# A change to a kernel

A Trainium2 kernel in raw Bass. Each change is traced through the code before it is run; then its result is given, and at the end why.

## The inputs

From the reference program:

~~~python
D_MODEL = 1024
BATCH = 1
SEQ = 512
DEPTH = 1
N_MIXERS = 4
QBLOCK = 128
NORM_EPS = 1e-6
NEG_BIG = -1e30
F32 = jnp.float32
DA_HEADS = 8
DA_HEAD_DIM = 64
DA_IN_WIDTH = 3 * DA_HEADS * 2 * DA_HEAD_DIM
NSA_HEADS = 16
NSA_KV_GROUPS = 2
NSA_HEAD_DIM = 64
NSA_QBLOCK = 64
CMP_BLOCK = 32
CMP_STRIDE = 16
CMP_HIDDEN = 256
SEL_BLOCK = 64
N_SELECT = 8
WINDOW = 512
NSA_IN_WIDTH = NSA_HEADS * NSA_HEAD_DIM + 6 * NSA_KV_GROUPS * NSA_HEAD_DIM + 3 * NSA_HEADS
GDN_HEADS = 8
GDN_HEAD_DIM = 128
GDN_CHUNK = 64
GDN_IN_WIDTH = 4 * GDN_HEADS * GDN_HEAD_DIM + 2 * GDN_HEADS
CONV_WIDTH = 4
LRU_WIDTH = D_MODEL
LRU_BLOCKS = 4
LRU_C = 8.0
N_GROUPS = 4
EXPERTS_PER_GROUP = 4
N_EXPERTS = N_GROUPS * EXPERTS_PER_GROUP
TOP_K_IN_GROUP = 2
D_EXPERT = 512
CTX_LEN = 256
GRID_W = 64
F_WIDTH = D_MODEL // 2
F_GROUPS = 4
F_GROUP_DIM = F_WIDTH // F_GROUPS
HEAD_DIM = 64
NA_WIDTH = D_MODEL - F_WIDTH
NA_HEADS = NA_WIDTH // HEAD_DIM
MIX_WIDTH = F_WIDTH + NA_WIDTH
WIN_ROWS_MAX = 8
def setup_inputs(seed=0):
    out = dict(first_inputs(seed))
    for name, value in second_inputs(seed + 1).items():
        if name != "x":
            out[name + "_2"] = value
    return out
def setup_inputs(seed=0):
    import zlib
    import numpy as np
    out = dict(_drawn_inputs(seed))
    spreads = {}
    factors = {'norm_ffn': 2.993,
     'da_q_norm': 4.668,
     'da_k_norm': 3.983,
     'da_lambda_q1': 2.874,
     'da_lambda_k2': 7.724,
     'da_subln': 3.412,
     'moe_b_group': 4.564,
     'moe_b_router': 8.0,
     'ctx_2': 2.855,
     'norm_g_2': 7.559,
     'b_ada_2': 3.702,
     'q_norm_g_2': 8.0,
     'k_norm_g_2': 8.0,
     'rel_bias_2': 40.174}
    for name, (base, spread) in spreads.items():
        noise = np.random.default_rng([zlib.crc32(name.encode()), seed]).standard_normal(out[name].shape)
        drawn = base * np.exp(spread * noise) if base else spread * noise
        out[name] = jnp.asarray(drawn.astype(out[name].dtype))
    for name, factor in factors.items():
        out[name] = (out[name] * factor).astype(out[name].dtype)
    return out
~~~

## The kernel

This version passes the check below. Parts that the changes do not touch are left out, as marked.

~~~python
from contextlib import ExitStack
import numpy as np
import concourse.bass as bass
from concourse import mybir
ALU = mybir.AluOpType
ACT = mybir.ActivationFunctionType
AX = mybir.AxisListType
F32 = mybir.dt.float32
I32 = mybir.dt.int32
U32 = mybir.dt.uint32
P = 128
SEQ, D = 512, 1024
TT = SEQ // P
KD = D // P
LAST = SEQ - P
EPS = 1e-6
HEADS, DH = 8, 64
CH = 512
QK_CHUNKS = 4
LAMBDA_INIT = 0.2
BIG = 1e30
GROUPS, PER_GROUP = 4, 4
EXPERTS = GROUPS * PER_GROUP
F = 512
FC = F // P
CAP, SUB = 96, 32
PASSES = 3
QUADS = EXPERTS // 4
SETS = QUADS * PASSES
SPILL = 10
ROWS = (SETS + SPILL) * P
TO_SUB = 1.5 * SUB * 2.0 ** 23
CTX = 256
CT = CTX // P
GRID = 64
ROWS_G = SEQ // GRID
H2 = 8
W2 = 512
QC, KC = 16, 32
KEY_COL = [0, 8, 24, 32]
SHIFT = [16, 8, 8, 0]
MASK = [0, 1, 1, 2]
REL_W = 63
FREQ = SEQ // 2 + 1
PARTS = {"f_in": 0, "f_gate": 1, "q": 2, "k": 3, "v": 4, "na_gate": 5}
SLOTS = 6
W_IN, W_OUT, W_MOE = 0, (6, 9), 10
ADA_CHUNKS = 6
ADA_ROWS_BEHIND = {("q1", 4): 0, ("k0", 1): 1, ("k0", 6): 2, ("k1", 4): 3, ("k1", 6): 4, ("unit", 16): 5}
ADA_SLOT = [4, 5, 1, 1, 2, 1]
UNITS_FIRST = 18
V_STEPS = 16
def unit(j):
    if j < QK_CHUNKS * TT:
        return divmod(j, TT)
    t, c = divmod(j - QK_CHUNKS * TT, 2)
    return QK_CHUNKS + c, t
def kernel_program(nc, A, out):
    with ExitStack() as ctx:
        build(nc, ctx, A, out)
def attention_steps(s):
    todo = []
    pair, second = divmod(s, 2)
    if s == 14:
        todo.append(("oT0", 0))
    if s < V_STEPS:
        todo.append(("v", 3 * pair + second))
    if s == 14:
        todo.append(("oT1", 0))
    if s < TT * HEADS:
        todo.append(("scores", s))
    if s == 10:
        todo.append(("o_first", 0))
    if 1 <= s <= TT * HEADS:
        todo.append(("pd", s - 1))
    if 2 <= s < TT * HEADS + 2:
        todo.append(("pdT", s - 2))
    if 16 <= s < TT * HEADS + 16:
        todo.append(("w_out", s - 16))
    if 3 <= s < TT * HEADS + 3:
        todo.append(("pv", s - 3))
    if s < V_STEPS and second:
        todo.append(("v", 3 * pair + 2))
    for name, at in (("o_raw0", 6), ("o_raw1", 10), ("o_mean", 11), ("o_norm", 12), ("oT0", 14), ("oT1", 14),
                     ("x_add0", 19), ("x_add1", 23)):
        t, rest = divmod(s - at, HEADS)
        if 0 <= t < TT and rest == 0 and (name, t) not in todo:
            todo.append((name, t))
    if s == HEADS * TT + 5:
        todo.append(("ctx", 0))
    if HEADS * TT + 7 <= s < HEADS * TT + 11:
        todo.append(("cxT", s - HEADS * TT - 7))
    if s == HEADS * TT + 6:
        todo.append(("norm2_first", 0))
    if s == HEADS * TT + 8:
        todo.append(("norm2", 0))
    if HEADS * TT + 11 <= s < HEADS * TT + 15:
        todo.append(("xT2", s - HEADS * TT - 11))
    return todo
ATTENTION_STEPS = HEADS * TT + 16
def moe_steps():
    todo = [("x", 0)]
    for q in range(QUADS):
        a, b, c = (PASSES * q + p for p in range(PASSES))
        if q == 0:
            todo += [("gate", a), ("up", a), ("gate", b), ("gate", c), ("picks", 0)]
        else:
            todo += [("gate", a), ("x", c), ("gate", b), ("gate", c), ("up", a)]
        todo += [("up", b), ("hid", a), ("up", c)]
        todo += [("hid", b), ("down", a)]
        if q == 0:
            todo.append(("last_T", 0))
        todo += [("hid", c), ("down", b)]
        if q < QUADS - 1:
            todo.append(("x", c + 1))
        todo.append(("down", c))
        if q < QUADS - 1:
            todo.append(("x", c + 2))
    return todo
def x_set_in(m, s):
    return s + 1 if m == 0 and s < PASSES - 1 else None
SUB_SETS = 4 * SETS
def moe_tile(s, j):
    q, p = divmod(s, PASSES)
    return q, (4 * p + j) // PASSES
FIRST_LOADS = [(0, 0), (1, 0), (0, 1), (0, 2), (0, 3), (1, 1)]
def moe_load(q, m, r):
    return W_MOE + (FIRST_LOADS.index((m, r)) if (q, m, r) < (1, 0, 0) and (m, r) in FIRST_LOADS else 12 * q + 4 * m + r)
PROJ2 = ([("ck", t) for t in range(CT)]
         + [("k", t) for t in range(TT)])
QK2 = PROJ2 + [("q", n) for n in range(4)]
SEVEN = ("q1", "k0", "k1"), ("v", "q", "u", "ng", "fg")
HALF = SEQ // 2
PRODUCTS = [("A11", "B11"), ("A12", "B21"), ("S2", "T2"), ("S1", "T1"), ("S3", "T3"), ("S4", "B22"), ("A22", "T4")]
SUMS_BEHIND = [None, 5, 1, 4, 3, 6, 7]
SUM_OF = {1: ("c11", 3, "c22"), 2: ("c22", 4, "c12"), 3: ("c22", 5, "c21"), 4: ("c21", 4, "c22"),
          5: ("c11", 2, "c11"), 6: ("c12", 6, "c12"), 7: ("c21", 7, "c21")}
Q_BLOCKS = [(1, 1), (0, 0), (0, 1), (1, 0)]
QK_T_BEHIND = {("q1", 2): [3], ("q1", 7): [4], ("k0", 1): [5], ("k0", 2): [6], ("k0", 3): [7], ("k0", 7): [8],
               ("k1", 1): [9], ("k1", 2): [10], ("k1", 3): [11], ("k1", 7): [12], ("unit", 16): [13, 14],
               ("unit", 17): [15]}
HEADS_T_BEHIND = {("v", 2): 5, ("q", 7): 6, ("u", 1): 7, ("u", 2): 8, ("u", 3): 9}
PAIRS = TT * H2 // 2
def last_rows_in(what, t, k):
    return 2 * t + k // 4 if what == "ck" and k % 4 == 3 else None
def x3_tile_in(what, t):
    return t + 1 if what == "k" and t < TT - 1 else None
FOURIER_AT = [0, 1, 3, 4, 6, 8]
OUT_AT = [10, 12, 14]
OUT_LAST = [(0, 3), (3, 5), (5, 8)]
EVEN, ODD = FREQ // 2 + 1, FREQ // 2
def mixer_steps(s):
    todo = []
    if s < PAIRS:
        todo.append(("scores", s))
    if s in FOURIER_AT:
        todo.append(("fourier", FOURIER_AT.index(s)))
    if s in OUT_AT:
        todo.append(("out_f", OUT_AT.index(s)))
    if s >= PAIRS:
        todo.append(("out_last", s - PAIRS))
    if 2 <= s < PAIRS + 2:
        todo.append(("pv", s - 2))
    for name, at in (("diag", 4), ("gate", 5)):
        c, late = divmod(s - at, 4)
        if 0 <= c < TT and late == 0:
            todo.append((name, c))
    if 1 <= s <= PAIRS:
        todo.append(("pT", s - 1))
    if s == PAIRS + 1:
        todo.append(("out_last", 2))
    return todo
MIXER_STEPS = PAIRS + 2
def build(nc, ctx, A, out):
    def sb(name, shape, dt=F32):
        return ctx.enter_context(nc.sbuf_tensor(name, shape, dt))
    def sem(name):
        return ctx.enter_context(nc.semaphore(name))
# ... lines 179 to 184 left out
    s_buf = sb("s_buf", [P, 2, 2, 512])
    pd = sb("pd", [P, 2, 512])
    pT = sb("pT", [P, 2, 512])
    o_sb = sb("o_sb", [P, D])
# ... lines 189 to 204 left out
    half = sb("half", [P, 8])
    q_scale = sb("q_scale", [P, 2 * HEADS])
    den = sb("den", [P, 2, 2])
    nmx = sb("nmx", [P, 2, 2])
# ... lines 209 to 257 left out
    sub_pick = s_buf[:, 1, 1, 0:2 * TT * SUB_SETS].rearrange("p (i s) -> p i s", i=2 * TT)
    slot_pick = pd[:, :, :].rearrange("p a (b n) -> p (a b) n", n=P)
    lam_in = buf_d[:, 2048:2048 + 4 * DH].rearrange("p (n d) -> p n d", n=4)
    lam_pr = buf_d[:, 2304:2304 + 2 * DH].rearrange("p (n d) -> p n d", n=2)
# ... lines 262 to 264 left out
    oT = hT
    qT = buf_c[:, :].rearrange("p (h n) -> p h n", h=HEADS)
    kT = buf_d[:, :].rearrange("p (h n) -> p h n", h=HEADS)
    xs2 = buf_c[:, :].rearrange("p (t d) -> p t d", t=TT)
    xT2 = buf_a[:, :].rearrange("p (k n) -> p k n", k=KD)
# ... lines 270 to 288 left out
    s_sum = buf_a[:, :].rearrange("p (s k n) -> p s k n", s=4, k=KD // 2)
    t_sum = {what: at.rearrange("p (s k n) -> p s k n", s=2, k=KD // 2) for what, at in
             (("v", ring[:, 3, 0:2048]), ("q", buf_d[:, 2048:4096]), ("u", ring[:, 3, 0:2048]),
              ("ng", buf_d[:, 2048:4096]), ("fg", ring[:, 3, 2048:4096]),
# ... lines 293 to 308 left out
    xn_d = nc.dram_tensor("xn_d", (SEQ, D), F32).ap()
    xq_d = nc.dram_tensor("xq_d", (SEQ, D), F32).ap()
    xn_quarters = xq_d.rearrange("t (q c) -> (t q) c", q=4)
    ids_d = nc.dram_tensor("ids_d", (ROWS, 1), I32).ap()
    y_d = nc.dram_tensor("y_d", (ROWS, D), F32).ap()
    v_d = nc.dram_tensor("v_d", (SEQ, W2), F32).ap()
    psum = ctx.enter_context(nc.psum_tensor("psum", [P, 8, 512], F32))
    SC = [psum[:, 0:2, :], psum[:, 2:4, :]]
    TP = [psum[:, 4, :], psum[:, 5, :]]
    MM = [psum[:, 6, :], psum[:, 7, :]]
# ... lines 319 to 323 left out
    def book(c, *key):
        turn[(c, *key)] = count[c]
        count[c] += 1
# ... lines 327 to 330 left out
    def book_behind(*place):
        for j in QK_T_BEHIND.get(place, []):
            book("tp", "qkT", j)
        if place in ADA_ROWS_BEHIND:
            book("tp", "ada_rows", ADA_ROWS_BEHIND[place])
# ... lines 336 to 344 left out
    for i in (16, 17):
        book_behind("unit", i)
    for s in range(ATTENTION_STEPS):
        for name, m in attention_steps(s):
            if name == "scores":
                book("sc", "scores", m)
            elif name == "v" and m % 4 == 0:
                book("mm", "proj", UNITS_FIRST + m // 4)
            elif name == "pdT":
                book("tp", "pdT", m)
            elif name == "pv" and m % 4 == 0:
                book("mm", "o", m // 4)
            elif name in ("oT0", "oT1"):
                book("tp", "oT", 2 * m + int(name[-1]))
            elif name == "w_out" and m % 4 == 0:
                book("mm", "w_out", m // 4)
            elif name == "xT2":
                book("tp", "xT2", 2 * m)
# ... lines 363 to 385 left out
    for i, item in enumerate(PROJ2):
        if item == ("ck", 1):
            book("tp", "x3T", 0)
            book("tp", "x3T", 1)
        if x3_tile_in(*item) is not None:
            for b in range(2):
                book("tp", "x3T", 2 * x3_tile_in(*item) + b)
# ... lines 393 to 400 left out
    for s in range(MIXER_STEPS):
        for name, m in mixer_steps(s):
            if name == "scores":
                book("sc", "scores2", m)
            elif name == "fourier":
# ... lines 406 to 410 left out
            elif name == "pT":
                book("tp", "pT2", 2 * m)
                book("tp", "pT2", 2 * m + 1)
            elif name == "pv" and m % 4 == 0:
                book("mm", "o2", m // 4)
            elif name == "gate":
# ... lines 417 to 424 left out
    def buf(c, n):
        return bufs[c][n % 2]
    x_half = {"A11": x3T[:, 0:4, 0:HALF], "A12": x3T[:, 4:8, 0:HALF], "A21": x3T[:, 0:4, HALF:SEQ],
              "A22": x3T[:, 4:8, HALF:SEQ], **{f"S{n + 1}": s_sum[:, n] for n in range(4)}}
    source = {"ck": "k", "k": "k", "v": "v", "q": "q", "u": "f_in", "ng": "na_gate", "fg": "f_gate"}
    def w_half(what):
        i = SEVEN[0].index(what) + 1 if what in SEVEN[0] else slot_of[source[what]][0]
        w = ring[:, i, :].rearrange("p (k n) -> p k n", k=KD)
        lo, hi = w[:, 0:4, :], w[:, 4:8, :]
        return {"B11": lo[:, :, 0:256], "B12": lo[:, :, 256:512], "B21": hi[:, :, 0:256], "B22": hi[:, :, 256:512],
                "T1": t_sum[what][:, 0], "T2": t_sum[what][:, 1], "T3": lo[:, :, 256:512], "T4": lo[:, :, 0:256]}
    def bank(f, j, step):
        n = 7 * j + step - 1
        b = sc_before % 2 if f else 0
        return [SC[b][:, 0, :], SC[1 - b][:, 0, :], SC[1 - b][:, 1, :], MM[0], MM[1], SC[b][:, 1, :]][n % 6]
    def claim(eng, c, n, more=0):
        if n >= 2:
            eng.wait_ge(free[c][n % 2], more + n // 2)
    def filled(eng, c, n, more=0):
        eng.wait_ge(full[c][n % 2], more + (n // 2 + 1))
    def drained(eng, c, n, more=0):
        eng.wait_ge(free[c][n % 2], more + (n // 2 + 1))
    def fill(ins, c, n):
        ins.then_inc(full[c][n % 2], 1)
    def drain(ins, c, n):
        ins.then_inc(free[c][n % 2], 1)
# ... lines 451 to 526 left out
    def spill_count(eng):
        eng.wait_ge(spill_ready, 1)
        return eng.value_load(spill_i[0:1, SPILL:SPILL + 1], min_val=0, max_val=SPILL)
    block = ctx.enter_context(nc.Block())
    @block.sync
    def _(sp):
        def load(i, src, k=KD):
            dst = ring[:, i % SLOTS, :].rearrange("p (k n) -> p k n", k=k)
            sp.dma_start(dst, src).then_inc(w_landed[i % SLOTS], 16)
# ... lines 536 to 544 left out
        def load_ada(c):
            sp.dma_start(ring[:, ADA_SLOT[c], :].rearrange("p (k n) -> p k n", k=KD),
                         w_ada[:, :, c * 512:(c + 1) * 512]).then_inc(ada_landed[c], 16)
# ... lines 548 to 551 left out
        with nc.allow_non_contiguous_dma(reason="small vectors laid along partitions"):
# ... lines 553 to 561 left out
            sp.dma_start(chan[:], A["chan"]).then_inc(second_loaded, 16)
        w_out = A["da_w_out"][0].rearrange("(k p) n -> p k n", p=P)
        with nc.allow_non_contiguous_dma(reason="small vectors laid along partitions"):
            sp.dma_start(gain2[:], A["norm_ffn"][0].rearrange("(p k) -> p k", p=P)).then_inc(late_loaded, 16)
# ... lines 566 to 585 left out
        for c in range(2):
            load(W_OUT[c], w_out[:, :, c * CH:(c + 1) * CH])
        def matrix(m, e):
            name = ("moe_w_gate", "moe_w_up", "moe_w_down")[m]
            src = A[name][0, e] if isinstance(e, int) else A[name][0, bass.ds(e, 1)].rearrange("a r n -> (a r) n")
            return src.rearrange("(p k) n -> p k n", p=P)
        def used(q, m, r):
            n = PASSES * q + min(r, PASSES - 1)
            if m == 2:
                filled(sp, "sc", turn["sc", "down", n])
            else:
                filled(sp, "mm", turn["mm", ("gate", "up")[m], n])
# ... lines 598 to 602 left out
        for i in [0, 1, 4, 2, 5, 3, *range(SLOTS, len(order))]:
            q, m, r = order[i]
            if i == 2:
                filled(sp, "sc", turn["sc", "scores", TT * HEADS - 1])
                for t in range(CT):
                    sp.dma_start(cx[:, t, :], A["ctx_2"][0, t * P:(t + 1) * P, :]).then_inc(ctx_loaded[t], 16)
# ... lines 609 to 620 left out
            elif i in (2, 5):
                filled(sp, "mm", turn["mm", "w_out", 2 * TT - (2 if i == 2 else 1)])
            else:
                used(*order[i - SLOTS])
# ... lines 625 to 636 left out
        def load2(name, src, k=KD, n=512):
            i, _ = slot_of[name]
            sp.dma_start(ring[:, i, 0:k * n].rearrange("p (k n) -> p k n", k=k), src).then_inc(w_landed[i], 16)
# ... lines 640 to 689 left out
    def _(pe):
        mm, transpose = nc.tensor.matmul, nc.tensor.transpose
        def landed(i, more=0):
            others = 1 if i >= SLOTS and i % SLOTS in (1, 2) else 0
            pe.wait_ge(w_landed[i % SLOTS], more * 16 + 16 * (i // SLOTS + 1 - others))
        def slot(i, k=KD):
            return ring[:, i % SLOTS, :].rearrange("p (k n) -> p k n", k=k)
        def transposes(n, blocks):
            for g, block_in in enumerate(blocks):
                last = transpose(buf("tp", n)[:, g * P:(g + 1) * P], block_in, ident[:])
            fill(last, "tp", n)
        def h_transposes(t):
            pe.wait_ge(x_loaded[t], 16)
            for b in range(2):
                n = turn["tp", "hT", 2 * t + b]
                claim(pe, "tp", n)
                transposes(n, [x[:, t, k * P:(k + 1) * P] for k in range(4 * b, 4 * b + 4)])
        pe.wait_ge(pool_consts, 1)
        h_transposes(0)
        def qk_transposes(j):
            if j < TT:
                drained(pe, "mm", turn["mm", "proj", j])
            else:
                pe.wait_ge(qk_scaled, j - TT + 1)
            n = turn["tp", "qkT", j]
            claim(pe, "tp", n)
            transposes(n, [pd[:, j % 2, g * P:(g + 1) * P] for g in range(4)])
        def work_behind(*place):
            for j in QK_T_BEHIND.get(place, []):
# ... lines 719 to 732 left out
        def seven_products(f, j):
            what = SEVEN[f][j]
            w = w_half(what)
            for step, (left, right) in enumerate(PRODUCTS, 1):
                before, b_step = divmod(7 * j + step - 1 - 6, 7)
                if before >= 0 and b_step == 0:
                    pe.wait_ge(p1_copied[f], before + 1)
# ... lines 740 to 771 left out
        for i in (0, 1, 2, 3, 16, 17):
# ... lines 773 to 799 left out
            work_behind("unit", i)
        for s in range(ATTENTION_STEPS):
            for name, m in attention_steps(s):
                t, h = divmod(m, HEADS)
                if name == "v":
                    j, piece = UNITS_FIRST + m // 4, m % 4
# ... lines 806 to 812 left out
                    if piece == 3:
                        fill(last, "mm", n)
                elif name == "scores":
                    n = turn["sc", "scores", m]
                    if m == 0:
                        drained(pe, "tp", turn["tp", "qkT", QK_CHUNKS * TT - 2])
# ... lines 819 to 826 left out
                    fill(last, "sc", n)
                elif name == "pdT":
                    n = turn["tp", "pdT", m]
                    pe.wait_ge(pd_ready, m + 1)
                    claim(pe, "tp", n)
                    transposes(n, [pd[:, m % 2, g * P:(g + 1) * P] for g in range(t + 1)])
                elif name == "pv":
                    n = turn["mm", "o", m // 4]
                    if h == 0:
                        drained(pe, "mm", turn["mm", "proj", QK_CHUNKS * TT + 2 * t])
                        drained(pe, "mm", turn["mm", "proj", QK_CHUNKS * TT + 2 * t + 1])
                    if m % 4 == 0:
                        claim(pe, "mm", n)
                    drained(pe, "tp", turn["tp", "pdT", m])
                    for g in range(t + 1):
                        last = mm(buf("mm", n)[:, (h % 4) * P:(h % 4 + 1) * P], pT[:, m % 2, g * P:(g + 1) * P],
                                  v[:, g, h * P:(h + 1) * P], start=(g == 0), stop=(g == t))
                    if m % 4 == 3:
                        fill(last, "mm", n)
                elif name in ("oT0", "oT1"):
                    t, b = m, int(name[-1])
                    pe.wait_ge(o_norm_ready, t + 1)
                    n = turn["tp", "oT", 2 * t + b]
                    claim(pe, "tp", n)
                    transposes(n, [o_sb[:, g * P:(g + 1) * P] for g in range(4 * b, 4 * b + 4)])
                elif name == "w_out":
                    t, c, piece = m // 8, m // 4 % 2, m % 4
                    n = turn["mm", "w_out", m // 4]
                    if piece == 0:
                        claim(pe, "mm", n)
# ... lines 857 to 877 left out
        def cv_products(lo, hi):
# ... lines 879 to 884 left out
            for piece in range(lo, hi):
                t, k = divmod(piece, KD)
                last = mm(buf("sc", n)[:, t, :], cxT[:, k, t * P:(t + 1) * P], ring[:, 1, k * 512:(k + 1) * 512],
                          start=(k == 0), stop=(k == KD - 1))
# ... lines 889 to 948 left out
        def hid_transposes(s):
            drained(pe, "mm", turn["mm", "up", s])
            n = turn["tp", "hid", s]
            claim(pe, "tp", n)
            transposes(n, [hid[:, s % 2, g * P:(g + 1) * P] for g in range(FC)])
# ... lines 954 to 1018 left out
        def chunk2(name, k=KD, n=512):
            i, landings = slot_of[name]
            pe.wait_ge(w_landed[i], landings)
            return ring[:, i, 0:k * n].rearrange("p (k n) -> p k n", k=k)
        def x3_transposes(t):
            pe.wait_ge(xs3_ready, t + 1)
            for b in range(2):
                n = turn["tp", "x3T", 2 * t + b]
                claim(pe, "tp", n)
                transposes(n, [xs3[:, t, k * P:(k + 1) * P] for k in range(4 * b, 4 * b + 4)])
        def last_rows(t):
            n = turn["sc", "last", t]
            claim(pe, "sc", n)
            if t == 0:
                drained(pe, "mm", turn["mm", "last_T"])
                drained(pe, "sc", turn["sc", "down", SETS - 1])
            for c in range(2):
                last = mm(buf("sc", n)[:, c, :], last_pick[:, t * P:(t + 1) * P],
                          y_last[:, c * 512:(c + 1) * 512], start=True, stop=True)
            fill(last, "sc", n)
        for i, (what, t) in enumerate(PROJ2):
# ... lines 1040 to 1042 left out
            for k in range(KD):
# ... lines 1044 to 1047 left out
                last = mm(buf("mm", n), left, w[:, k, :], start=(k == 0), stop=(k == KD - 1))
                if k == 5 and x3_tile_in(what, t) is not None:
                    x3_transposes(x3_tile_in(what, t))
                if (what, t, k) == ("ck", 1, 3):
                    x3_transposes(0)
                if last_rows_in(what, t, k) is not None:
                    last_rows(last_rows_in(what, t, k))
            fill(last, "mm", n)
            if i >= 1 and PROJ2[i - 1] in QK2:
# ... lines 1057 to 1059 left out
                claim(pe, "tp", n)
                transposes(n, [pd[:, j % 2, g * P:(g + 1) * P] for g in range(4)])
        def heads_T(j):
            if j < len(PROJ2):
                drained(pe, "mm", turn["mm", *QK2[j]])
            else:
                pe.wait_ge(q_scaled, j - len(PROJ2) + 1)
            n = turn["tp", "qkT2", j]
            claim(pe, "tp", n)
            transposes(n, [pd[:, j % 2, g * P:(g + 1) * P] for g in range(4)])
        for j, what in enumerate(SEVEN[1]):
            chunk2(source[what])
# ... lines 1072 to 1074 left out
            seven_products(1, j)
        def out_products(n, t, first):
            claim(pe, "sc", n)
            for a in range(2):
                w = gated_chunk(a)
                for k in range(first, first + 4):
                    last = mm(buf("sc", n)[:, a, :], mixT[:, k, t * P:(t + 1) * P], w[:, k, :],
                              start=(k == first), stop=(k == first + 3))
                if a == 0 and first == 4:
                    last.then_inc(out_half, 1)
            fill(last, "sc", n)
        def out_last(piece):
            n, t = turn["sc", "out_f", TT - 1], TT - 1
            if piece == 0:
                claim(pe, "sc", n)
            for i in range(*OUT_LAST[piece]):
                a, k = divmod(i, 4)
                last = mm(buf("sc", n)[:, a, :], mixT[:, k, t * P:(t + 1) * P], gated_chunk(a)[:, k, :],
                          start=(k == 0), stop=(k == 3))
            if piece == 2:
                fill(last, "sc", n)
        def gated_chunk(a):
            i, _ = slot_of[f"w_out{a}"]
            pe.wait_ge(w_out_gated, KD * (a + 1))
            return ring[:, i, :].rearrange("p (k n) -> p k n", k=KD)
        drained(pe, "tp", turn["tp", "qkT2", len(QK2) - 2])
        drained(pe, "tp", turn["tp", "qkT2", len(QK2) - 1])
        for s in range(MIXER_STEPS):
            for name, m in mixer_steps(s):
                c, g = divmod(m, 4)
                if name == "scores":
                    n = turn["sc", "scores2", m]
                    claim(pe, "sc", n)
# ... lines 1108 to 1153 left out
                elif name == "pT":
                    drained(pe, "sc", turn["sc", "scores2", m])
                    for hh in range(2):
                        n = turn["tp", "pT2", 2 * m + hh]
                        claim(pe, "tp", n)
                        transposes(n, [s_buf[:, m % 2, hh, b * P:(b + 1) * P] for b in range(4)])
                elif name == "pv":
                    n = turn["mm", "o2", c]
                    if m == 0:
# ... lines 1163 to 1191 left out
    def _(act):
        S = nc.scalar
# ... lines 1194 to 1202 left out
        def v_copy(i):
            c, t = unit(i)
            n = turn["mm", "proj", i]
            filled(act, "mm", n)
            drain(S.copy(v[:, t, (c - QK_CHUNKS) * CH:(c - QK_CHUNKS + 1) * CH], buf("mm", n)), "mm", n)
        def qk_copy(j):
# ... lines 1209 to 1213 left out
            if j == 12:
                act.wait_ge(lam_sum, 1)
            c, m = divmod(j, 4)
            dst, g = (qT, 0) if c < 2 else (kT, 1)
            if c == 0:
# ... lines 1219 to 1226 left out
        def copies_behind(*place):
            for j in QK_T_BEHIND.get(place, []):
                qk_copy(j)
        def first_squares(j, src):
            if j >= 2:
                act.wait_ge(qk_ms_ready, j - 1)
            if j < TT:
                act.wait_ge(rstd_ready, j + 1)
                ins = S.activation(pT[:, j % 2, :], src, ACT.Square, scale=rstd[:, j:j + 1])
            else:
                ins = S.activation(pT[:, j % 2, :], src, ACT.Square)
            ins.then_inc(sq_ready, 1)
# ... lines 1239 to 1270 left out
        def norm2_squares(t):
            for c in range(2):
                drained(act, "mm", turn["mm", "w_out", 2 * t + c])
            S.activation(xs2[:, t, :], x[:, t, :], ACT.Square, accum_out=ssq[:, 4 + t:5 + t]).then_inc(ssq_ready, 1)
        act.wait_ge(lam_sum, 1)
        S.activation(lam[:, 2:4], lam[:, 0:2], ACT.Exp).then_inc(lam_exp, 1)
        for s in range(ATTENTION_STEPS):
            for name, m in attention_steps(s):
                t, h = divmod(m, HEADS)
                if name == "v" and m % 4 == 3:
                    v_copy(UNITS_FIRST + m // 4)
                elif name == "scores":
                    drained(act, "sc", turn["sc", "scores", m])
                    for c in range(2):
                        sc = s_buf[:, m % 2, c, 0:(t + 1) * P]
                        last = S.activation(sc, sc, ACT.Exp, bias=nmx[:, m % 2, c:c + 1], scale=-1.0,
                                            accum_out=den[:, m % 2, c:c + 1])
                    last.then_inc(exp_ready, 1)
                elif name == "pdT":
                    n = turn["tp", "pdT", m]
                    filled(act, "tp", n)
                    drain(S.copy(pT[:, m % 2, 0:(t + 1) * P], buf("tp", n)[:, 0:(t + 1) * P]), "tp", n)
                elif name == "o_raw1":
                    drained(act, "mm", turn["mm", "o", 2 * m + 1])
                    S.activation(oT[:, :, m * P:(m + 1) * P], o_sb[:].rearrange("p (h e) -> p h e", h=HEADS),
                                 ACT.Square).then_inc(o_sq_ready, 1)
                elif name in ("oT0", "oT1"):
                    t, b = m, int(name[-1])
                    act.wait_ge(gains_scaled, 2)
# ... lines 1300 to 1345 left out
        def y_copy(s):
            n = turn["sc", "down", s]
            filled(act, "sc", n)
            if s == SETS - 1:
                drain(S.copy(y_last.rearrange("p (m n) -> p m n", m=2), buf("sc", n)), "sc", n)
                return
            if s >= 2:
                act.wait_ge(y_stored[s % 2], 16 * (s // 2))
            drain(S.copy(y_sb[:, s % 2, :].rearrange("p (m n) -> p m n", m=2), buf("sc", n)), "sc", n)
            drained(act, "sc", n)
            act.dma_start(y_d[s * P:(s + 1) * P, :], y_sb[:, s % 2, :]).then_inc(y_stored[s % 2], 16)
# ... lines 1357 to 1394 left out
        def qk_squares(j):
            n = turn["mm", *QK2[j]]
            filled(act, "mm", n)
            if j >= 2:
                act.wait_ge(qk_ms_ready, qk_from + j - 1)
            S.activation(pT[:, j % 2, :], buf("mm", n), ACT.Square).then_inc(sq_ready, 1)
        def norm3_squares(t):
            act.wait_ge(x2_ready, t + 1)
            if t >= 1:
                act.wait_ge(ssq_ready, 8 + t)
            S.activation(s_buf[:, 0].rearrange("p a n -> p (a n)"), x[:, t, :], ACT.Square,
                         accum_out=ssq[:, t:t + 1]).then_inc(ssq_ready, 1)
        def x3_scaled(t):
            n = turn["tp", "x3T", 2 * t]
            filled(act, "tp", n)
            for k in range(4):
                last = S.activation(x3T[:, k, t * P:(t + 1) * P], buf("tp", n)[:, k * P:(k + 1) * P], ACT.Identity,
                                    bias=mod_sh[:, 0, k:k + 1], scale=mod_g[:, 0, k:k + 1])
            drain(last, "tp", n)
        def block_squares(j, src):
            act.wait_ge(qk_ms_ready, qk_from + j - 1)
            S.activation(pT[:, j % 2, :], src, ACT.Square).then_inc(sq_ready, 1)
# ... lines 1417 to 1433 left out
        for i, (what, t) in enumerate(PROJ2):
# ... lines 1435 to 1437 left out
            if (what, t) == ("ck", 1):
                x3_scaled(0)
            if x3_tile_in(what, t) is not None:
                x3_scaled(x3_tile_in(what, t))
            qk_squares(QK2.index((what, t)))
            if i >= 1:
                heads_T(i - 1)
        def summed(n):
            act.wait_ge(sum_done[1], 7 * j + n)
        def silu(n, dst, src):
            th, ch = Q_BLOCKS[n]
            rows = dst[:, 2 * ch:2 * ch + 2, th * HALF:(th + 1) * HALF]
            S.activation(rows, src.rearrange("p (f n) -> p f n", f=2), ACT.Silu).then_inc(gate_done, 1)
# ... lines 1451 to 1486 left out
        for s in range(MIXER_STEPS):
            for name, m in mixer_steps(s):
                if name == "scores":
                    n = turn["sc", "scores2", m]
                    act.wait_ge(neg_max, m + 1)
# ... lines 1492 to 1513 left out
    def _(dve):
        V = nc.vector
        links = [0]
        def link(ins):
            links[0] += 1
            ins.then_inc(dve_done, 1)
            dve.wait_ge(dve_done, links[0])
        def norm1(t):
            dve.wait_ge(ssq_ready, t + 1)
            V.tensor_scalar(ms[:, t:t + 1], ssq[:, t:t + 1], 1.0 / D, EPS, ALU.mult, ALU.add).then_inc(ms_ready, 1)
        def h_copies(t):
            for b in range(2):
                n = turn["tp", "hT", 2 * t + b]
                filled(dve, "tp", n)
                drain(V.tensor_tensor(hT[:, 4 * b:4 * b + 4, t * P:(t + 1) * P],
                                      buf("tp", n).rearrange("p (k n) -> p k n", k=4),
                                      gain1[:, 4 * b:4 * b + 4].unsqueeze(2).to_broadcast([P, 4, P]), ALU.mult), "tp", n)
# ... lines 1531 to 1554 left out
        def ada_sums(*place):
            if place in ada_in:
                ada_out(ada_in[place])
        def first_lambda():
            dve.wait_ge(late_loaded, 10 * 16)
            link(V.tensor_tensor(lam_pr[:], lam_in[:, 0:2, :], lam_in[:, 2:4, :], ALU.mult))
            V.tensor_reduce(lam[:, 0:2], lam_pr[:], AX.X, ALU.add).then_inc(lam_sum, 1)
# ... lines 1562 to 1576 left out
        def row_sum(f, n):
            left, right, op = {1: ("A21", "A22", ALU.add), 2: ("S1", "A11", ALU.subtract),
                               3: ("A11", "A21", ALU.subtract), 4: ("A12", "S2", ALU.subtract)}[n]
            if n == 1 and f == 0:
                dve.wait_ge(h_scaled, TT)
            elif n == 1:
                drained(dve, "tp", turn["tp", "x3T", 2 * (TT - 1)])
                drained(dve, "tp", turn["tp", "x3T", 2 * (TT - 1) + 1])
            elif n in (2, 4):
                dve.wait_ge(s_ready[f], 1 if n == 2 else 2)
            V.tensor_tensor(x_half[f"S{n}"], x_half[left], x_half[right], op).then_inc(s_ready[f], 1)
        two = lambda ap: ap.rearrange("p (t n) -> p t n", t=2)
        def block_sum(f, j, n, dst=None):
            left, step, out = SUM_OF[n]
            dve.wait_ge(product_done[f], 7 * j + step)
            if n == 1:
                dve.wait_ge(p1_copied[f], j + 1)
            elif n in (2, 4):
                dve.wait_ge(sum_done[f], 7 * j + n - 1)
            V.tensor_tensor(two(part[out]) if dst is None else dst, two(part[left]), two(bank(f, j, step)),
                            ALU.add).then_inc(sum_done[f], 1)
        def first_mean(j):
# ... lines 1599 to 1601 left out
            if j < 2 * TT:
                if j == 0:
                    dve.wait_ge(q_scale_ready, 1)
                sums, means = qk_st[:, b, 0, :], qk_st[:, b, 1, :]
                scales = q_scale[:, 0:HEADS]
                if j >= TT:
                    ch = Q_BLOCKS[j % 4][1]
                    sums, means = (ap.rearrange("p (a g) -> p a g", a=2) for ap in (sums, means))
                    scales = q_scale[:, HEADS + 4 * ch:HEADS + 4 * ch + 4].unsqueeze(1).to_broadcast([P, 2, 4])
                V.scalar_tensor_tensor(out=means, in0=sums, scalar=DH * EPS, in1=scales,
                                       op0=ALU.add, op1=ALU.mult).then_inc(qk_ms_ready, 1)
            else:
                V.tensor_scalar(qk_st[:, b, 1, :], qk_st[:, b, 0, :], 1.0 / DH, EPS, ALU.mult, ALU.add).then_inc(qk_ms_ready, 1)
        def first_scale(j, src):
            b = j % 2
            dve.wait_ge(qk_rstd_ready, j + 1)
            if j >= 2:
                filled(dve, "tp", turn["tp", "qkT", j - 2])
            dst = pd[:, b, :].rearrange("p (g d) -> p g d", d=DH)
            factor = qk_st[:, b, 2, :].unsqueeze(2).to_broadcast([P, 8, DH])
            src = src.rearrange("p (g d) -> p g d", d=DH)
# ... lines 1623 to 1628 left out
        def scale_rows(t):
            filled(dve, "mm", turn["mm", "proj", t])
            dve.wait_ge(rstd_row_ready, 1)
            rows = hT[:, :, t * P:(t + 1) * P]
            V.tensor_tensor(rows, rows, bank(0, 0, 6)[:, t * P:(t + 1) * P].unsqueeze(1).to_broadcast([P, KD, P]),
                            ALU.mult).then_inc(h_scaled, 1)
# ... lines 1635 to 1662 left out
        for j in range(3):
            at = 4 * j + 4
            half_sum(0, j, 4)
            if j == 0:
# ... lines 1667 to 1681 left out
            block_sum(0, j, 5)
            first_mean(at)
            block_sum(0, j, 6)
            ada_sums(SEVEN[0][j], 6)
            first_scale(at, part["c22"])
            first_mean(at + 1)
            if j == 1:
                first_lambda()
            first_scale(at + 1, part["c11"])
            first_mean(at + 2)
            block_sum(0, j, 7)
            first_scale(at + 2, part["c12"])
            ada_sums(SEVEN[0][j], 7)
            first_mean(at + 3)
            first_scale(at + 3, part["c21"])
        ada_out(ADA_CHUNKS - 1)
        dve.wait_ge(ada_added, 4)
# ... lines 1699 to 1715 left out
        def norm2(tiles):
            for t in tiles:
                dve.wait_ge(ssq_ready, 4 + t + 1)
                V.tensor_scalar(ms[:, 4 + t:5 + t], ssq[:, 4 + t:5 + t], 1.0 / D, EPS, ALU.mult, ALU.add).then_inc(ms_ready, 1)
            for t in tiles:
                dve.wait_ge(rstd_ready, 4 + t + 1)
                V.tensor_scalar(xs2[:, t, :].rearrange("p (k q) -> p q k", k=KD),
                                x[:, t, :].rearrange("p (q k) -> p q k", k=KD),
                                rstd[:, 4 + t:5 + t], None, ALU.mult).then_inc(xs2_ready, 1)
        for s in range(ATTENTION_STEPS):
            for name, m in attention_steps(s):
                t, h = divmod(m, HEADS)
                b = m % 2
                w = (t + 1) * P
                if name == "scores":
                    n = turn["sc", "scores", m]
                    filled(dve, "sc", n)
                    if m >= 2:
# ... lines 1734 to 1738 left out
                    drain(last, "sc", n)
                elif name == "pd":
                    dve.wait_ge(exp_ready, m + 1)
                    V.reciprocal(rden[:, t % 2, h:h + 1], den[:, b, 0:1])
# ... lines 1743 to 1745 left out
                    if m >= 2:
                        filled(dve, "tp", turn["tp", "pdT", m - 2])
                    V.scalar_tensor_tensor(out=pd[:, b, 0:w], in0=s_buf[:, b, 1, 0:w], scalar=ratio[:, b, 1:2],
                                           in1=s_buf[:, b, 0, 0:w], op0=ALU.mult, op1=ALU.add).then_inc(pd_ready, 1)
                elif name in ("o_raw0", "o_raw1", "o_first"):
                    if (name, m) == ("o_raw1", 0):
                        continue
                    t, g = m, 0 if name == "o_raw0" else 1
                    if t > 0 and g == 0:
                        filled(dve, "tp", turn["tp", "oT", 2 * t - 1])
                    n = turn["mm", "o", 2 * t + g]
                    filled(dve, "mm", n)
                    drain(V.tensor_tensor(o_sb[:, g * 512:(g + 1) * 512].rearrange("p (h e) -> p h e", h=4),
                                          buf("mm", n).rearrange("p (h e) -> p h e", h=4),
                                          rden[:, t % 2, 4 * g:4 * g + 4].unsqueeze(2).to_broadcast([P, 4, P]),
                                          ALU.mult), "mm", n)
                elif name == "o_mean":
                    dve.wait_ge(o_sq_ready, m + 1)
                    link(V.tensor_reduce(o_st[:, 0, :], oT[:, :, m * P:(m + 1) * P], AX.X, ALU.add))
                    V.tensor_scalar(o_st[:, 1, :], o_st[:, 0, :], 1.0 / P, EPS, ALU.mult, ALU.add).then_inc(o_ms_ready, 1)
                elif name == "o_norm":
                    dve.wait_ge(o_rstd_ready, m + 1)
                    o3 = o_sb[:].rearrange("p (h e) -> p h e", h=HEADS)
                    V.tensor_tensor(o3, o3, o_st[:, 2, :].unsqueeze(2).to_broadcast([P, HEADS, P]),
                                    ALU.mult).then_inc(o_norm_ready, 1)
                elif name in ("x_add0", "x_add1"):
                    c = int(name[-1])
                    n = turn["mm", "w_out", 2 * m + c]
                    filled(dve, "mm", n)
                    xt = x[:, m, c * CH:(c + 1) * CH]
# ... lines 1776 to 1799 left out
        def wide(ap, k):
            return ap.unsqueeze(2).to_broadcast([P, TT, k])
        n = turn["mm", "router"]
        filled(dve, "mm", n)
# ... lines 1804 to 1807 left out
        def first_of_max(out_ap, values, top, k=4):
            link(V.tensor_tensor(r_b[:], values, wide(top, k), ALU.is_equal))
            link(V.tensor_tensor(r_c[:], r_b[:], prio[:].unsqueeze(1).to_broadcast([P, TT, k]), ALU.mult))
            link(V.tensor_reduce(r_m[:, 5, :], r_c[:], AX.X, ALU.max))
            link(V.tensor_tensor(out_ap, r_c[:], wide(r_m[:, 5, :], k), ALU.is_equal))
# ... lines 1813 to 1858 left out
        for i in range(2 * TT):
            c, t = divmod(i, TT)
            V.tensor_scalar(slot_pick[:, i, :].rearrange("p (q n) -> p q n", q=4),
                            slots_iota[:, 0:SUB].unsqueeze(1).to_broadcast([P, 4, SUB]), slot_f[:, i:i + 1],
# ... lines 1863 to 1874 left out
        before = s_buf[:, 0, 0, 0:SPILL * EXPERTS].rearrange("p (o e) -> p o e", o=SPILL)
# ... lines 1876 to 1894 left out
        def last_picks():
            link(V.tensor_scalar(slot_f[:], at_row, -1.0, float((SETS - 1) * P), ALU.mult, ALU.add))
            for i in range(2 * TT):
                c, t = i % 2, i // 2
                j = c * TT + t
                V.tensor_scalar(slot_pick[:, j, :], slots_iota, slot_f[:, j:j + 1], weight[:, c, t:t + 1],
                                ALU.is_equal, ALU.mult).then_inc(last_ready, 1)
        def x_turn(s):
            if s == 0:
# ... lines 1904 to 1910 left out
                dve.sem_inc(x_turned, 1)
                return
            dve.wait_ge(xg_ready[s % 2], 64 * ((s + 1) // 2))
            if s >= 4:
# ... lines 1915 to 1920 left out
        def by_row(ap):
            return ap.rearrange("p (q k) -> p q k", k=FC)
        for name, s in moe_steps():
            if name == "x":
                x_turn(s)
            elif name == "gate" and x_set_in(0, s) is not None:
                x_turn(x_set_in(0, s))
            elif name == "picks":
# ... lines 1929 to 1951 left out
        def add_gathered(t, ranks=(0, 1)):
            for c in ranks:
                dve.wait_ge(yg_ready[(2 * t + c) % 4], 16 * ((2 * t + c) // 4 + 1))
                link(V.scalar_tensor_tensor(out=x[:, t, :], in0=yg[(2 * t + c) % 4], scalar=weight[:, c, t:t + 1],
                                            in1=x[:, t, :], op0=ALU.mult, op1=ALU.add))
            if ranks[-1] == 1:
                dve.sem_inc(yg_used, 1)
        def add_last(t):
            n = turn["sc", "last", t]
            filled(dve, "sc", n)
            xt = x[:, t, :].rearrange("p (c n) -> p c n", c=2)
            drain(V.tensor_tensor(xt, xt, buf("sc", n), ALU.add), "sc", n)
            drained(dve, "sc", n)
            dve.sem_inc(x2_ready, 1)
        qk_from = QK_CHUNKS * TT
        def norm3_mean(t):
            dve.wait_ge(ssq_ready, 8 + t + 1)
            V.tensor_scalar(ms[:, t:t + 1], ssq[:, t:t + 1], 1.0 / D, EPS, ALU.mult, ALU.add).then_inc(ms_ready, 1)
        def norm3(t):
            dve.wait_ge(rstd_ready, 8 + t + 1)
            V.tensor_scalar(xs3[:, t, :], x[:, t, :], rstd[:, t:t + 1], None, ALU.mult).then_inc(xs3_ready, 1)
        def x3_scaled(t):
            n = turn["tp", "x3T", 2 * t + 1]
            filled(dve, "tp", n)
            for k in range(4, KD):
                last = V.tensor_scalar(x3T[:, k, t * P:(t + 1) * P], buf("tp", n)[:, (k - 4) * P:(k - 3) * P],
                                       mod_g[:, 0, k:k + 1], mod_sh[:, 0, k:k + 1], ALU.mult, ALU.add)
            drain(last, "tp", n)
        def qk_mean(j):
            b = j % 2
            dve.wait_ge(sq_ready, qk_from + j + 1)
            link(V.tensor_reduce(qk_st[:, b, 0, :], pT[:, b, :].rearrange("p (g d) -> p g d", d=DH), AX.X, ALU.add))
            V.tensor_scalar(qk_st[:, b, 1, :], qk_st[:, b, 0, :], 1.0 / DH, EPS, ALU.mult, ALU.add).then_inc(qk_ms_ready, 1)
        def qk_scale(j, src):
            b = j % 2
            dve.wait_ge(qk_rstd_ready, qk_from + j + 1)
            if j >= 2:
                filled(dve, "tp", turn["tp", "qkT2", j - 2])
            return V.tensor_tensor(pd[:, b, :].rearrange("p (g d) -> p g d", d=DH),
                                   src.rearrange("p (g d) -> p g d", d=DH),
                                   qk_st[:, b, 2, :].unsqueeze(2).to_broadcast([P, 8, DH]), ALU.mult)
        def qk_scale_unit(j):
            n = turn["mm", *QK2[j]]
            filled(dve, "mm", n)
            drain(qk_scale(j, buf("mm", n)), "mm", n)
# ... lines 1997 to 2091 left out
        def mirrored(m, n):
            y = yT[:, 2 * (m - 2):2 * (m - 2) + 2, :]
            even, odd = buf("sc", n)[:, :, 0:EVEN], buf("sc", n)[:, :, 256:384]
            sin_even = sin_part[:, 2 * (m - 2):2 * (m - 2) + 2, 1:128]
            sin_odd = sin_part[:, 2 * (m - 2):2 * (m - 2) + 2, 256:384]
            filled(dve, "sc", n)
            dve.wait_ge(sin_ready, m - 1)
            V.tensor_copy(y[:, :, 0:257:256], even[:, :, 0:EVEN:EVEN - 1])
            V.tensor_tensor(y[:, :, 2:255:2], even[:, :, 1:128], sin_even, ALU.add)
            V.tensor_tensor(y[:, :, 258:511:2], even[:, :, 1:128][:, :, ::-1], sin_even[:, :, ::-1], ALU.subtract)
            V.tensor_tensor(y[:, :, 1:256:2], odd, sin_odd, ALU.add)
            drain(V.tensor_tensor(y[:, :, 257:512:2], odd[:, :, ::-1], sin_odd[:, :, ::-1], ALU.subtract), "sc", n)
        def add_out_f(n, t):
            filled(dve, "sc", n)
            xt = x[:, t, :].rearrange("p (a n) -> p a n", a=2)
            drain(V.tensor_tensor(xt, xt, buf("sc", n), ALU.add), "sc", n)
            drained(dve, "sc", n)
        def add_out(n, t, a):
            if a == 0:
                dve.wait_ge(out_half, t + 1)
            else:
                filled(dve, "sc", n)
            xt = x[:, t, a * CH:(a + 1) * CH]
            ins = V.tensor_tensor(xt, xt, buf("sc", n)[:, a, :], ALU.add)
            if a == 0:
                ins.then_inc(out_ready, 1)
                dve.wait_ge(out_ready, t + 1)
            else:
                drain(ins, "sc", n)
        for s in range(MIXER_STEPS):
            for name, m in mixer_steps(s):
                c, g = divmod(m, 4)
                if name == "scores":
                    n = turn["sc", "scores2", m]
                    filled(dve, "sc", n)
# ... lines 2127 to 2169 left out
    def _(pool):
        G = nc.gpsimd
        links = [0]
        def link(ins):
            links[0] += 1
            ins.then_inc(pool_done, 1)
            pool.wait_ge(pool_done, links[0])
        link(G.memset(half[:], -0.5))
        link(G.memset(ones[:], 1.0))
        G.affine_select(out=ident[:], in_=ones[:], compare_op=ALU.is_equal, fill=0.0, base=0,
                        pattern=[[1, P]], channel_multiplier=-1).then_inc(pool_consts, 1)
        for h in range(HEADS):
            last = G.memset(q_scale[:, 2 * h:2 * h + 2], 4.0 ** -(h + 1) / DH)
        last.then_inc(q_scale_ready, 1)
        def power(dst, src, width, signal):
            G.tensor_tensor(dst, src, half[:, 0:width], ALU.pow).then_inc(signal, 1)
        def norm1_power(t):
            pool.wait_ge(ms_ready, t + 1)
            power(rstd[:, t:t + 1], ms[:, t:t + 1], 1, rstd_ready)
# ... lines 2189 to 2220 left out
        def norm2_power(t):
            pool.wait_ge(ms_ready, TT + t + 1)
            power(rstd[:, 4 + t:5 + t], ms[:, 4 + t:5 + t], 1, rstd_ready)
# ... lines 2224 to 2270 left out
        def gather_rows(t):
            if t >= 2:
                pool.wait_ge(yg_used, t - 1)
            for c in range(2):
                i = 2 * t + c
                pool.indirect_dma_start(out=yg[i % 4], out_offset=None, in_=y_d,
                                        in_offset=bass.IndirectOffsetOnAxis(ap=row_i[:, c, t:t + 1], axis=0)
                                        ).then_inc(yg_ready[i % 4], 16)
        def norm3_power(t):
            pool.wait_ge(ms_ready, 8 + t + 1)
            power(rstd[:, t:t + 1], ms[:, t:t + 1], 1, rstd_ready)
        def qk_power(j):
            pool.wait_ge(qk_ms_ready, QK_CHUNKS * TT + j + 1)
            power(qk_st[:, j % 2, 2, :], qk_st[:, j % 2, 1, :], 8, qk_rstd_ready)
# ... lines 2285 to 2293 left out
        def bias_table(i):
            shift = (16, 8, 0)[i]
            G.tensor_tensor(bias[i].rearrange("p (h r n) -> p r h n", h=H2, r=ROWS_G),
                            mask[:, i, :].unsqueeze(1).unsqueeze(1).to_broadcast([P, ROWS_G, H2, KC]),
                            rel[:, :, :, shift:shift + KC], ALU.subtract).then_inc(bias_ready, 1)
# ... lines 2299 to 2325 left out
_NAMES = ["x", "norm_mix", "norm_ffn", "da_w_in", "da_q_norm", "da_k_norm", "da_lambda_q1", "da_lambda_k1",
# ... lines 2327 to 2340 left out
        first = np.clip(q - QC // 2, 0, GRID - QC)[:, None]
# ... lines 2342 to 2344 left out
def kernel(**inputs):
# ... lines 2346 to 2351 left out
    for name in _NAMES:
        a = _np.ascontiguousarray(inputs[name])
        arrays[f"in_{name}"] = a
        A[name] = nc.dram_tensor(f"in_{name}", a.shape, _mybir.dt.from_np(a.dtype), kind="ExternalInput").ap()
# ... lines 2356 to 2358 left out
    for name, a in {"rel_pad": rel_pad, **_shape_constants()}.items():
        arrays[f"in_{name}"] = a
        A[name] = nc.dram_tensor(f"in_{name}", a.shape, _mybir.dt.from_np(a.dtype), kind="ExternalInput").ap()
    out = nc.dram_tensor("out_0", (1, SEQ, D), F32, kind="ExternalOutput").ap()
# ... lines 2363 to 2366 left out
~~~

## The check

Each version is built for the chip and then run in the instruction-level simulator with its race detector on. The run must end, and the outputs must be finite and agree with the reference within bounds. A version can fail by a data race, a semaphore race, a deadlock, NaN or inf, wrong values, a read of memory that it has not written, or a refusal by the build. The simulator fills memory that was never written with NaN and refuses most reads of bytes that still belong to an earlier tile.

## Change 1, to the kernel above

~~~diff
--- before.py
+++ after.py
@@ -58,33 +58,51 @@
 def kernel_program(nc, A, out):
     with ExitStack() as ctx:
         build(nc, ctx, A, out)
-def attention_steps(s):
+def attention_steps(i):
+    first, second = 2 * i, 2 * i + 1
     todo = []
-    pair, second = divmod(s, 2)
-    if s == 14:
+    if first == 14:
         todo.append(("oT0", 0))
-    if s < V_STEPS:
-        todo.append(("v", 3 * pair + second))
-    if s == 14:
+    if first < V_STEPS:
+        todo.append(("v", 3 * i))
+    if first == 14:
         todo.append(("oT1", 0))
-    if s < TT * HEADS:
-        todo.append(("scores", s))
-    if s == 10:
+    if first < V_STEPS:
+        todo.append(("v", 3 * i + 1))
+    if first == 10:
         todo.append(("o_first", 0))
-    if 1 <= s <= TT * HEADS:
-        todo.append(("pd", s - 1))
-    if 2 <= s < TT * HEADS + 2:
-        todo.append(("pdT", s - 2))
-    if 16 <= s < TT * HEADS + 16:
-        todo.append(("w_out", s - 16))
-    if 3 <= s < TT * HEADS + 3:
-        todo.append(("pv", s - 3))
-    if s < V_STEPS and second:
-        todo.append(("v", 3 * pair + 2))
-    for name, at in (("o_raw0", 6), ("o_raw1", 10), ("o_mean", 11), ("o_norm", 12), ("oT0", 14), ("oT1", 14),
-                     ("x_add0", 19), ("x_add1", 23)):
+    for s in (first, second):
+        if s < TT * HEADS:
+            todo.append(("scores", s))
+    for s in (first, second):
+        if s < TT * HEADS:
+            todo.append(("pd", s))
+    for s in (first, second):
+        if 2 <= s < TT * HEADS + 2:
+            todo.append(("pdT", s - 2))
+    t, rest = divmod(first - 14, HEADS)
+    if 1 <= t < TT and rest == 0:
+        todo += [("oT0", t), ("oT1", t)]
+    if first < V_STEPS:
+        todo.append(("v", 3 * i + 2))
+    for s in (first, second):
+        if 16 <= s < TT * HEADS + 16:
+            todo.append(("w_out", s - 16))
+        if s < TT * HEADS + 2:
+            continue
+        todo += tail_steps(s)
+    for s in (first, second):
+        if 2 <= s < TT * HEADS + 2:
+            todo.append(("pv", s - 2))
+    for s in (first, second):
+        if s < TT * HEADS + 2:
+            todo += tail_steps(s)
+    return todo
+def tail_steps(s):
+    todo = []
+    for name, at in (("o_raw0", 6), ("o_raw1", 10), ("o_mean", 11), ("o_norm", 12), ("x_add0", 19), ("x_add1", 23)):
         t, rest = divmod(s - at, HEADS)
-        if 0 <= t < TT and rest == 0 and (name, t) not in todo:
+        if 0 <= t < TT and rest == 0:
             todo.append((name, t))
     if s == HEADS * TT + 5:
         todo.append(("ctx", 0))
@@ -97,7 +115,7 @@
     if HEADS * TT + 11 <= s < HEADS * TT + 15:
         todo.append(("xT2", s - HEADS * TT - 11))
     return todo
-ATTENTION_STEPS = HEADS * TT + 16
+ATTENTION_STEPS = HEADS * TT // 2 + 8
 def moe_steps():
     todo = [("x", 0)]
     for q in range(QUADS):
~~~

### Trace

1. Hunks.
 - `attention_steps(i)` now emits heads `first=2i` and `second=2i+1` together: v 3i, 3i+1; scores; pd; pdT s-2; oT; v 3i+2; w_out; pv s-2; tails. It touches the turns of `sc`, `tp`, `mm` and reuse of `s_buf`, `pd`, `pT`, `nmx`, `den`, `rden`, `o_sb`, `oT`.
 - pd moves from s-1 to s, pv from s-3 to s-2. oT for t>=1 moves ahead of w_out.
 - `tail_steps(s)` holds o_raw, o_mean, o_norm, x_add, ctx, cxT, norm2 and xT2. It runs before pv for s>=34 and after pv below that.
 - `ATTENTION_STEPS` becomes 24. No shape or allocation changes.

2. Coverage. i=0..23 gives s=0..47, as 48 steps did. v: i=0..7 gives pieces 0..23, six units 18..23. scores and pd: i=0..15. pdT and pv: s=2..33, i=1..16, m=0..31. w_out: s=16..47, m=0..31. oT: first=14, 22, 30, 38 gives t=0..3; t=0 comes from the top lines and `1 <= t` excludes a duplicate. The last x_add1 is s=47. For s=32,33 the `continue` skips the early tail and the last loop supplies it. Nothing is lost or doubled.

3. `mm` turns in list order: u18(i0), u19(i1), o0(i1), u20(i2), o1(i3), u21(i4), u22(i5), o2(i5), u23(i6), o3(i7), w0(i8), o4(i9), w1(i10), o5(i11), w2(i12), o6(i13), w3(i14), o7(i15), w4(i16), w5(i18), w6(i20), w7(i22). Claiming one needs the one two places earlier drained. Could that wait be circular?
 - o0 needs u18: piece 3 is the first v of i1, and ACT copies it there.
 - u20 is piece 8, after pdT in i2. u19 fills with piece 7, earlier in i2.
 - o1 at pv 4 (i3) needs o0: pv 3 filled it in i2, and o_raw0 (s=6) drains it in i3 waiting only for that fill.
 - u21 needs u20: piece 11 in i3.
 - u22 is piece 16, at the head of i5, and needs o1, filled by pv 7 in i4. `o_first` stands before scores in i5, so DVE drains o1 without needing any PE work of i5. Had it stayed behind scores 10, PE would stop at v 16 and DVE at scores 10; the list order closes this.
 - o2 needs u21 (piece 15, first in i5). u23 (piece 20, i6) needs u22 (piece 19, earlier in i6).
 - o3 (i7) needs o2: filled by pv 11 in i6, drained by o_raw0 t=1 (s=14). That waits for `oT` 1, which PE issues at the head of i7, before pv 12.

4. Later `mm` trips. w0 needs u23 (piece 23, i7). o4 at i9 needs o3: pv 15 in i8, o_raw1 s=18 in i9. w1 at i10 needs w0: piece 3 in i9, x_add0 s=19 in i9. o5 at i11 needs o4: pv 19 in i10, o_raw0 s=22. o7 at i15 needs o6: pv 27 in i14, o_raw0 s=30. At the end, w5 at i18 needs o7: pv 31 in i16, o_raw1 s=34 in i17. w6 at i20 needs w4: piece 19 and x_add0 s=35, both in i17, with w_out 19 listed before tail 35. No cycle. Two simultaneously open groups always sit on adjacent turns, hence different banks, so neither start flag clears the other's written-bits.

5. Scores and pd. PE issues scores 2i and 2i+1 before pdT 2i-2. Does DVE need those pdTs to drain the scores? DVE does scores 2i, 2i+1 first; its lines 1734 to 1738 are left out, but every pd through 2i-1 was issued in step i-1, at least as far along as before. The sc claims need drains 2i-2 and 2i-1 from step i-1. Then pd 2i waits `filled(... "pdT", m - 2)`, which PE issues right after the scores, waiting for `pd_ready` 2i-1 and its `tp` claim. ACT exp 2i waits the DVE drain, not pd. The chain runs forward.

6. `pT` is the tightest reuse. ACT writes `pT[:, m % 2]` in pdT m after only `filled(act, "tp", n)`. Can pv m-2 still be reading it? In step i PE issues pdT 2i-2, 2i-1, then pv 2i-2, 2i-1. pdT 2i and 2i+1 belong to step i+1, behind both pvs. The Trainium skill's TensorE page says matmuls start and complete in program order, so that fill implies pv m-2 finished. The write is covered. pv itself waits `drained(pe, "tp", pdT m)`, now in the same step; ACT supplies it from a copy needing only PE work issued earlier.

7. `pd` has the `filled` wait for m>=2. For m=0,1 the old DVE order was also scores 0, scores 1, pd 0, so pd 0 keeps its predecessors; pd 1 formerly had scores 2 before it. Is it still free of the QK transposes? Scores 0 waits drained qkT 14. That wait alone leaves qkT 15, read from pd[1]. In PE order qkT 15 is behind `("unit", 17)`, before the attention loop, so scores 1's fill implies that transpose completed. Closed.

8. `s_buf`, `nmx`, `den`: exp m reuses half b after DVE's scores m, which follows pd m-2 on one queue. `rden[:, t % 2]`: o_raw1 of t is in i=4t+5, while pd of t+2 starts in i=4t+8. `rden` heads 4..7 are written by i=4t+3. Closed.

9. `o_sb` and `oT`. `oT` aliases `hT`. ACT's square for t=0 writes tile 0 in i5, while units 18 up read tiles 1..3; tile 3's last piece is i7 and its square is s=34. oT t waits `o_norm_ready`: s=12, 20, 28, 36 are i6, 10, 14, 18, each before oT at i7, 11, 15, 19. The `o_sb` overwrite by the next o_raw0 keeps its oT wait. o0 and o1 share a parity, as do each tile's two groups, so the ACT wait covers both halves.

10. `tp` order: i11 gives pdT 20, 21, oT 2, 3; ACT walks the same list and drains in it. Each tile's oT is two turns long, so pdT 22 and 23 claim after ACT's drains of oT 2 and 3. At i7 both oT precede scores on both engines.

11. Tail. norm2_first s=38 follows x_add1 t=1 (s=31), norm2 s=40 follows x_add1 t=2 (s=39). `filled(sp, "sc", scores 31)` still marks the last scores read. Pool's loop is left out; the pow order of means (s=11+8t) before norm2 is kept by s.

12. Nothing found breaks. The riskiest access is ACT's `pT` write in pdT m, closed by pv m-2 being issued before pdT m; next is v 16's claim, closed by `o_first` ahead of scores 10. Forecast: the version passes, with residual risk in the omitted waits.

Verdict before the run: it passes the check (chance of passing: 88 in 100).

### Result

The version passed the check.

## Why change 1 passed

A near version deadlocked:

~~~text
DeadlockException: Deadlock detected!
simulate(): machine quiescent with 53 timeline(s) still parked — deadlock:
  core 0 I-101: parked on SemWait { wait: SyncWait { sync_type: semaphore, id: 104, ant_name: Some("mm_full0"), wait_mode: sem_ge_imm, wait_value: Some(7), wait_reg: None }, receive_overhead_ns: 0 }
  core 0 I-1087: parked on SemWait { wait: SyncWait { sync_type: semaphore, id: 110, ant_name: Some("mm_free0"), wait_mode: sem_ge_imm, wait_value: Some(6), wait_reg: None }, receive_overhead_ns: 29 }
[cut]
~~~

From that version to this one:

~~~diff
--- before.py
+++ after.py
@@ -70,9 +70,9 @@
     if first < V_STEPS:
         todo.append(("v", 3 * i + 1))
+    if first == 10:
+        todo.append(("o_first", 0))
     for s in (first, second):
         if s < TT * HEADS:
             todo.append(("scores", s))
-    if first == 10:
-        todo.append(("o_first", 0))
     for s in (first, second):
         if s < TT * HEADS:
@@ -81,4 +81,7 @@
         if 2 <= s < TT * HEADS + 2:
             todo.append(("pdT", s - 2))
+    t, rest = divmod(first - 14, HEADS)
+    if 1 <= t < TT and rest == 0:
+        todo += [("oT0", t), ("oT1", t)]
     if first < V_STEPS:
         todo.append(("v", 3 * i + 2))
@@ -98,8 +101,7 @@
 def tail_steps(s):
     todo = []
-    for name, at in (("o_raw0", 6), ("o_raw1", 10), ("o_mean", 11), ("o_norm", 12), ("oT0", 14), ("oT1", 14),
-                     ("x_add0", 19), ("x_add1", 23)):
+    for name, at in (("o_raw0", 6), ("o_raw1", 10), ("o_mean", 11), ("o_norm", 12), ("x_add0", 19), ("x_add1", 23)):
         t, rest = divmod(s - at, HEADS)
-        if 0 <= t < TT and rest == 0 and (name, t) not in (("oT0", 0), ("oT1", 0)):
+        if 0 <= t < TT and rest == 0:
             todo.append((name, t))
     if s == HEADS * TT + 5:
~~~

The tightest place is the two-bank `mm` rotation. Piece `("v", 16)` opens unit 22 in step 5 and its `claim` needs group o1 drained. DVE drains o1 in `o_first`. PE meets `("v", 16)` before scores 10, so `o_first` must also come before `("scores", 10)`, and the listed order puts it there.

The near version listed `o_first` after the scores. PE waits for o1's drain, DVE waits for the fill of scores 10, and PE issues those scores only after the claim. With six earlier `mm` turns (inferred from `(0, 1, 2, 3, 16, 17)`; some bookings are left out), unit 22 is turn 12. Its claim is `mm_free0` >= 6 and its fill is `mm_full0` >= 7, both in the message. Which engine holds the second wait is not named.

The other moved lines break a second cycle, not run in isolation. In step 11, pv 20 opens o5 and needs o4. `o_raw0` of tile 2 drains o4 after waiting for `turn["tp", "oT", 2 * t - 1]`, oT 3. The near version issued oT 3 behind pv 20; here `("oT0", t), ("oT1", t)` stand before pv. o7 and oT 5 repeat this in step 15.

The rule, from the code: whatever a `claim` waits for must not need work that PE issues behind that claim.

On a chip. No chip run of this version is shown, and a pass in the simulator leaves that open.

The trace in hindsight. Step 3 decided it: it named `o_first` before scores 10 as what frees the claim of `("v", 16)`, the cycle that the near run's message fits. Step 4 is incomplete rather than false. "o5 at i11 needs o4: pv 19 in i10, o_raw0 s=22" leaves out that this `o_raw0` also waits for oT 3, and "o7 at i15 needs o6" leaves out oT 5. Step 9 places the oT pairs in i11 and i15 but never ties them to those claims. Step 5 passed over left-out DVE lines, step 11 over Pool's loop, and the turn lists over some bookings. The pass settles, for the simulator, the doubt about omitted waits.

To carry over. When per-engine work follows one shared step list and steps are merged, take each two-buffer claim and follow its drain through every wait of the draining engine, including waits on other buffers, checking that none needs work listed behind the claim.
